# A change to a kernel

A Trainium2 kernel in Tile. Each change is traced through the code before it is run; then its result is given, and at the end why.

## The inputs

From the reference program:

~~~python
D_MODEL = 1024
BATCH = 1
SEQ = 1024
DEPTH = 1
DEC_BATCH = 1
DEC_SEQ = 64
PAST_LEN = 128
CHUNK = 64
EPS = 1e-6
ROPE_THETA = 10000.0
N_HEADS_A = 8
N_KV_A = 2
GROUP_A = N_HEADS_A // N_KV_A
HD_A = 64
D_ATT_A = N_HEADS_A * HD_A
D_KV_A = N_KV_A * HD_A
N_IDX_HEADS = 8
D_IDX = 32
D_QIDX = N_IDX_HEADS * D_IDX
IDX_SCALE = (N_IDX_HEADS * D_IDX) ** -0.5
TOPK_MAX = 256
Q_BLOCK = 128
POOL_WINDOWS = (2, 4, 8, 16)
N_POOL_GROUPS = 4
POOL_GROUP = 128
D_POOL = N_POOL_GROUPS * POOL_GROUP
POOL_HIST = 15
N_MEM = 256
N_HEADS_M = 4
HD_M = 128
D_MEM_ATT = N_HEADS_M * HD_M
N_BRANCH = 3
D_FF = -(-(8 * D_MODEL) // (3 * 256)) * 256
IN_WIDTHS = (D_ATT_A, D_KV_A, D_KV_A, D_QIDX, D_IDX, N_IDX_HEADS, D_POOL, D_MEM_ATT, N_BRANCH * D_MODEL)
D_IN = D_ATT_A + 2 * D_KV_A + D_QIDX + D_IDX + N_IDX_HEADS + D_POOL + D_MEM_ATT + N_BRANCH * D_MODEL
kernel_name = 'hybrid_dsa_pool_memory_streaming_step'
_drawn_inputs = setup_inputs
def setup_inputs(seed: int = 0) -> dict:
    key = jax.random.key(seed)
    ks = jax.random.split(key, 32)
    f32 = jnp.float32
    L = DEPTH
    def nrm(k, shape, scale):
        return jax.random.normal(k, shape, f32) * scale
    def gain(k, shape):
        return 1.0 + 0.1 * jax.random.normal(k, shape, f32)
    return {
        'x_prompt': nrm(ks[0], (BATCH, SEQ, D_MODEL), 1.0),
        'x_sample': nrm(ks[1], (DEC_BATCH, DEC_SEQ, D_MODEL), 1.0),
        'mem_prompt': nrm(ks[2], (BATCH, N_MEM, D_MODEL), 1.0),
        'cache_a_k': nrm(ks[3], (L, DEC_BATCH, PAST_LEN, N_KV_A, HD_A), 1.0),
        'cache_a_v': nrm(ks[4], (L, DEC_BATCH, PAST_LEN, N_KV_A, HD_A), 1.0),
        'cache_idx_k': nrm(ks[5], (L, DEC_BATCH, PAST_LEN, D_IDX), 1.0),
        'cache_pool': nrm(ks[6], (L, DEC_BATCH, POOL_HIST, D_POOL), 1.0),
        'cache_mem_k': nrm(ks[7], (L, DEC_BATCH, N_MEM, N_HEADS_M, HD_M), 1.0),
        'cache_mem_v': nrm(ks[8], (L, DEC_BATCH, N_MEM, N_HEADS_M, HD_M), 1.0),
        'g_mix': gain(ks[9], (L, D_MODEL)),
        'w_in': nrm(ks[10], (L, D_MODEL, D_IN), D_MODEL ** -0.5),
        'g_qa': gain(ks[11], (L, HD_A)),
        'g_ka': gain(ks[12], (L, HD_A)),
        'g_kidx': gain(ks[13], (L, D_IDX)),
        'g_qm': gain(ks[14], (L, HD_M)),
        'g_mem': gain(ks[15], (L, D_MODEL)),
        'w_mem_kv': nrm(ks[16], (L, D_MODEL, 2 * D_MEM_ATT), D_MODEL ** -0.5),
        'g_km': gain(ks[17], (L, HD_M)),
        'w_pool': nrm(ks[18], (L, N_POOL_GROUPS, POOL_GROUP, POOL_GROUP), POOL_GROUP ** -0.5),
        's_pool': gain(ks[19], (L, D_POOL)),
        'w_oa': nrm(ks[20], (L, D_ATT_A, D_MODEL), D_ATT_A ** -0.5),
        'w_ob': nrm(ks[21], (L, D_POOL, D_MODEL), D_POOL ** -0.5),
        'w_om': nrm(ks[22], (L, D_MEM_ATT, D_MODEL), D_MEM_ATT ** -0.5),
        'w_out': nrm(ks[23], (L, D_MODEL, D_MODEL), D_MODEL ** -0.5),
        'g_ffn': gain(ks[24], (L, D_MODEL)),
        'w_gate': nrm(ks[25], (L, D_MODEL, D_FF), D_MODEL ** -0.5),
        'w_up': nrm(ks[26], (L, D_MODEL, D_FF), D_MODEL ** -0.5),
        'w_down': nrm(ks[27], (L, D_FF, D_MODEL), D_FF ** -0.5),
    }
def setup_inputs(seed=0):
    import zlib
    import numpy as np
    out = dict(_drawn_inputs(seed))
    spreads = {}
    factors = {'g_qa': 4.926, 'g_qm': 8.0}
    for name, (base, spread) in spreads.items():
        noise = np.random.default_rng([zlib.crc32(name.encode()), seed]).standard_normal(out[name].shape)
        drawn = base * np.exp(spread * noise) if base else spread * noise
        out[name] = jnp.asarray(drawn.astype(out[name].dtype))
    for name, factor in factors.items():
        out[name] = (out[name] * factor).astype(out[name].dtype)
    return out
~~~

## The kernel

This version passes the check below. Parts that the changes do not touch are left out, as marked.

~~~python
from contextlib import ExitStack
import concourse.bass as bass
import concourse.tile as tile
from concourse import mybir
from concourse._compat import with_exitstack
from concourse.masks import make_identity
F32 = mybir.dt.float32
F32R = mybir.dt.float32r
AF = mybir.ActivationFunctionType
OP = mybir.AluOpType
AX = mybir.AxisListType
PSUM = bass.MemoryType.PSUM
DRAM = bass.MemoryType.DRAM
D = 1024
KT = D // 128
SEQ = 1024
DEC = 64
PAST = 128
T = SEQ + DEC
NB = 9
TS = [(b * 128, min(128, T - b * 128)) for b in range(NB)]
CH = [(0, 364), (364, 362), (726, 362)]
OCH = [(0, 384), (384, 384), (768, 320)]
SETS = [(0, 512), (512, 576)]
ACH = [(0, 256), (256, 256), (512, 288), (800, 288)]
EPS = 1e-6
HA, HDA = 8, 64
HI, DI = 8, 32
IDX_SCALE = (HI * DI) ** -0.5
NF = 2816 // 128
NP = NF // 2
NEG = -1e30
FPT, FSG = 3, 2
ACT_SEL = (3, 5, 7)
DVE_SEL = (8, 2, 4, 6)
INADM = -3.0e38
F16 = mybir.dt.float16
I32 = mybir.dt.int32
WINDOWS = (2, 4, 8, 16)
@with_exitstack
def encoder_step(ctx: ExitStack, tc: tile.TileContext, a: dict, o: list):
    nc = tc.nc
    V, A, G, PE, SP = nc.vector, nc.scalar, nc.gpsimd, nc.tensor, nc.sync
    const = ctx.enter_context(tc.tile_pool(name="const", bufs=1))
    wp = ctx.enter_context(tc.tile_pool(name="wp", bufs=1))
    wl = ctx.enter_context(tc.tile_pool(name="wl", bufs=1))
    dram = ctx.enter_context(tc.tile_pool(name="dram", bufs=1, space=DRAM))
    ps1_c = tc.tile_pool(name="ps1", bufs=1, space=PSUM)
# ... lines 49 to 51 left out
    ident = const.tile([128, 128], F32, name="ident")
    make_identity(nc, ident)
    ident_r = const.tile([128, 128], F32R, name="ident_r")
    V.tensor_copy(ident_r, ident)
    mone = const.tile([128, 1], F32, name="mone")
    V.memset(mone, -1.0)
    mhalf = const.tile([128, 8], F32, name="mhalf")
    V.memset(mhalf, -0.5)
    def bcast_row(dst, src, off, n):
        SP.dma_start(dst, bass.AP(tensor=src.tensor, offset=src.offset + off, ap=[[0, 128], [1, n]]))
    def col(name, src, n):
        t = const.tile([128, n], F32, name=name)
        SP.dma_start(t, src.rearrange("(c p) -> p c", p=128))
        return t
    def mm(dt=F32):
        return psum[0].tile([128, 512], dt, name="mm", tag="mm", bufs=n_mm[0])
    n_tr = [2]
    def tr(dt=F32):
        return psum[0].tile([128, 1024], dt, name="tr", tag="tr", bufs=n_tr[0])
    def lo_of(lo, src, hi):
        V.tensor_tensor(lo, src, hi.bitcast(F32), op=OP.subtract)
    turn = [0]
    third = [0]
    def round_hi(hi, src):
        turn[0] += 1
        if third[0] and (turn[0] % 2 or third[0] > 1):
            A.copy(hi, src)
        else:
            G.tensor_scalar(hi, src, 1.0, 1.0, op0=OP.mult, op1=OP.mult)
    def split_tiles():
        return [wl.tile([128, 1024], F32R, name=nm, tag=nm, bufs=2) for nm in ("whi", "wlo")]
    def wblock(src, shape, raw=None, hl_=None):
        n = 1
        for s in shape:
            n *= s
        letters = "abc"[:len(shape)]
        pat = f"p ({' '.join(letters)}) -> p {' '.join(letters)}"
        kw = {l: s for l, s in zip(letters, shape)}
        raw = (raw_tile() if raw is None else raw)[:, :n]
        hi, lo = [t[:, :n] for t in (hl_ or split_tiles())]
        SP.dma_start(raw.rearrange(pat, **kw), src)
        round_hi(hi, raw)
        lo_of(lo, raw, hi)
        return hi.rearrange(pat, **kw), lo.rearrange(pat, **kw)
    def matmul3(ps, pairs):
        n = len(pairs) * 3
        i = 0
        for lh, ll, rh, rl in pairs:
            for l, r in ((lh, rh), (lh, rl), (ll, rh)):
                PE.matmul(ps, l, r, start=i == 0, stop=i == n - 1)
                i += 1
    def rstd(r, ss, inv):
        G.tensor_scalar(r, ss, inv, EPS, op0=OP.mult, op1=OP.add)
        G.tensor_tensor(r, r, mhalf[:r.shape[0], :r.shape[1]], op=OP.pow)
    def transpose_split(src, n, hi, lo):
        for g in range(0, KT, 4):
            ps = mm()
            for k in range(4):
                PE.transpose(ps[:, k * 128:k * 128 + n], src[:n, (g + k) * 128:(g + k + 1) * 128], ident[:n, :n])
            pv = ps.rearrange("p (k t) -> p k t", t=128)[:, :, :n]
            A.copy(hi[:, g:g + 4], pv)
            lo_of(lo[:, g:g + 4], pv, hi[:, g:g + 4])
    def row_norm(pool, xt, n, g):
        h = pool.tile([128, D], F32, name="h", tag="h", bufs=2)
        ss = pool.tile([128, 1], F32, name="ss", tag="ss", bufs=3)
        A.activation(h[:n], xt[:n], AF.Square, accum_out=ss[:n])
        r = pool.tile([128, 1], F32, name="rs", tag="rs", bufs=3)
        rstd(r[:n], ss[:n], 1.0 / D)
        V.scalar_tensor_tensor(h[:n], xt[:n], r[:n], g[:n], op0=OP.mult, op1=OP.mult)
        return h
    def rope(pool, out, src, n, heads, hd, C, S):
        half = hd // 2
        sz = heads * hd
        t1 = pool.tile([128, 288], F32, name="rope1", tag="rope1", bufs=1)[:n, :sz].rearrange("p (h d) -> p h d", h=heads)
        t2 = pool.tile([128, 288], F32, name="rope2", tag="rope2", bufs=1)[:n, :sz].rearrange("p (h d) -> p h d", h=heads)
        V.tensor_tensor(t1, src, C[:n, None, :].to_broadcast([n, heads, hd]), op=OP.mult)
        V.tensor_tensor(t2[:, :, :half], src[:, :, half:], S[:n, None, :half].to_broadcast([n, heads, half]), op=OP.mult)
        V.tensor_tensor(t2[:, :, half:], src[:, :, :half], S[:n, None, half:].to_broadcast([n, heads, half]), op=OP.mult)
        V.tensor_tensor(out, t1, t2, op=OP.add)
    def token_major(w, b, n_out):
        t0, n = TS[b]
        ps = mm()[:n, :n_out]
        matmul3(ps, [(hh[:, k, t0:t0 + n], hl[:, k, t0:t0 + n], w[0][:, k], w[1][:, k]) for k in range(KT)])
        return ps
    def tm_weights(pool, src, n, bufs=1):
        hi = pool.tile([128, KT, n], F32R, name="tmhi", tag="tmhi", bufs=bufs)
        lo = pool.tile([128, KT, n], F32R, name="tmlo", tag="tmlo", bufs=bufs)
        step = 1024 // n
        for k0 in range(0, KT, step):
            k1 = min(KT, k0 + step)
            raw = wp.tile([128, 1024], F32, name="raw", tag="raw", bufs=3)[:, :(k1 - k0) * n]
            raw = raw.rearrange("p (k j) -> p k j", j=n)
            SP.dma_start(raw, src[:, k0:k1])
            round_hi(hi[:, k0:k1], raw)
            lo_of(lo[:, k0:k1], raw, hi[:, k0:k1])
        return hi, lo
    def chunks_of(n):
        return [(0, n)] if n <= 512 else [(0, n // 2), (n // 2, n // 2)]
    def bank_view(ps, n):
        c = chunks_of(n)
        return ps.rearrange("p (c x) -> p c x", x=512)[:, :len(c), :c[0][1]]
    def as_view(t, n):
        return t.rearrange("p (c x) -> p c x", x=chunks_of(n)[0][1])
    side_m = dram.tile([KT, 2, 128, T], F32, name="side_m")
    side_a = dram.tile([KT, 2, 128, T], F32, name="side_a")
    gate_b = dram.tile([KT, 128, T], F32, name="gate_b")
    q_a = dram.tile([T, 512], F32, name="q_a")
    q_m = dram.tile([T, 512], F32, name="q_m")
    k_t = dram.tile([128, 2, 2, SEQ + PAST + DEC], F32, name="k_t")
    v_a = dram.tile([T, 128], F32, name="v_a")
    mem_k = dram.tile([256, 512], F32, name="mem_k")
    mem_v = dram.tile([256, 512], F32, name="mem_v")
    def xrows(b):
        return a["x_prompt"][b * 128:(b + 1) * 128] if b < 8 else a["x_sample"]
    def raw_tile():
        return wp.tile([128, 1024], F32, name="raw", tag="raw", bufs=3)
    def head_norm(pool, ps, n, heads, hd, out):
        junk = pool.tile([128, 128], F32, name="hjunk", tag="hjunk", bufs=1)
        ss = pool.tile([128, heads], F32, name="hss", tag="hss", bufs=2)
        for h in range(heads):
            A.activation(junk[:n, :hd], ps[:, h * hd:(h + 1) * hd], AF.Square, accum_out=ss[:n, h:h + 1])
        r = pool.tile([128, heads], F32, name="hr", tag="hr", bufs=2)
        rstd(r[:n], ss[:n], 1.0 / hd)
        pv = ps.rearrange("p (h d) -> p h d", h=heads)
        V.tensor_tensor(out, pv, r[:n, :, None].to_broadcast([n, heads, hd]), op=OP.mult)
    def gate_block(w, xh_, xl_, ps):
        matmul3(ps, [(w[0][:, k], w[1][:, k], xh_[:, k], xl_[:, k]) for k in range(KT)])
    sel_c = tc.tile_pool(name="sel", bufs=1, side="right")
    sel = sel_c.__enter__()
    nkey = [128 * (b + 1) for b in range(8)] + [PAST + DEC]
    score = [sel.tile([128, nkey[b]], F32, name=f"score{b}") for b in range(NB)]
    hpool_c = tc.tile_pool(name="hpool", bufs=1, side="right")
    fil = hpool = hpool_c.__enter__()
    hh = hpool.tile([128, KT, T], F32R, name="hh")
    hl = hpool.tile([128, KT, T], F32R, name="hl")
    def fraw():
        return fil.tile([128, 1024], F32, name="fraw", tag="fraw", bufs=1)
    def fgate(f):
        return wblock(a["w_gates"][f], (KT, 128), fraw())
    def fps(cn):
        return psum[0].tile([128, 512], F32, name="fl", tag="fl", bufs=n_fl[0])[:, :cn]
    def fsig(w, c0, cn):
        ps = fps(cn)
        gate_block(w, hh[:, :, c0:c0 + cn], hl[:, :, c0:c0 + cn], ps)
        sg = fil.tile([128, 384], F32, name="fsg", tag="fsg", bufs=FSG)[:, :cn]
        A.activation(sg, ps, AF.Tanh, scale=0.5)
        return sg
    first = []
    ip_c = tc.tile_pool(name="idx", bufs=1)
    ip = ip_c.__enter__()
    with tc.tile_pool(name="xphase", bufs=1) as xp:
        gmix = xp.tile([128, D], F32, name="gmix")
        for b in range(NB):
            t0, n = TS[b]
            xt = xp.tile([128, D], F32, name="xt", tag="xt", bufs=2) if b % 2 else raw_tile()
# ... lines 207 to 209 left out
            junk = xp.tile([128, D], F16, name="xjunk", tag="xjunk", bufs=1)
            ss = xp.tile([128, 1], F32, name="ss", tag="ss", bufs=3)
            A.activation(junk[:n], xt[:n], AF.Square, accum_out=ss[:n])
            r = xp.tile([128, 1], F32, name="rs", tag="rs", bufs=3)
# ... lines 214 to 221 left out
    V.tensor_scalar(spool_c, spool_c, 0.5, None, op0=OP.mult)
    if True:
        cosi = ip.tile([128, NB, DI], F32, name="cosi")
        sini = ip.tile([128, NB, DI], F32, name="sini")
        SP.dma_start(cosi, a["cos_i"].rearrange("(b p) d -> p b d", p=128))
        SP.dma_start(sini, a["sin_i"].rearrange("(b p) d -> p b d", p=128))
        gk = ip.tile([128, DI], F32, name="gk")
        bcast_row(gk, a["g_kidx"], 0, DI)
        w = tm_weights(ip, a["w_idx"], 296)
        kstack = ip.tile([128, SEQ + PAST + DEC], F32R, name="kstack")
        def stack_key(src, n, c0):
            k4 = ip.tile([128, 4, DI], F32R, name="k4", tag="k4", bufs=2)
            A.copy(k4[:n, 0:2], src[:, None, :].to_broadcast([n, 2, DI]))
            V.tensor_tensor(k4[:n, 2:4], src[:, None, :].to_broadcast([n, 2, DI]),
                            k4[:n, 0:2].bitcast(F32), op=OP.subtract)
            ps = mm(F32R)
            PE.transpose(ps[:, :n], k4[:n].rearrange("p s d -> p (s d)"), ident_r[:n, :n])
            A.copy(kstack[:, c0:c0 + n], ps[:, :n])
        ck = ip.tile([128, DI], F32, name="ck")
        SP.dma_start(ck, a["cache_idx_k"])
        stack_key(ck, 128, SEQ)
        def idx_proj(b):
            t0, n = TS[b]
            ps = token_major(w, b, 296)
            junk = ip.tile([128, DI], F32, name="junk", tag="junk", bufs=1)
            ss = ip.tile([128, 1], F32, name="ss", tag="ss", bufs=2)
            A.activation(junk[:n], ps[:, 256:288], AF.Square, accum_out=ss[:n])
            r = ip.tile([128, 1], F32, name="r", tag="r", bufs=2)
            rstd(r[:n], ss[:n], 1.0 / DI)
            qk = ip.tile([128, 9, DI], F32, name="qk", tag="qk", bufs=2)
            A.copy(qk[:n, :8].rearrange("p h d -> p (h d)"), ps[:, :256])
            V.scalar_tensor_tensor(qk[:n, 8], ps[:, 256:288], r[:n], gk[:n], op0=OP.mult, op1=OP.mult)
            wv = ip.tile([128, HI], F32, name="wv", tag="wv", bufs=4)
            A.mul(wv[:n], ps[:, 288:296], IDX_SCALE)
            qr = ip.tile([128, 9, DI], F32, name="qr", tag="qr", bufs=3)
# ... lines 257 to 259 left out
        def idx_trans(b, qr, wv):
# ... lines 261 to 264 left out
            q4 = ip.tile([128, HI, 4, DI], F32R, name="q4", tag="q4", bufs=1)
# ... lines 266 to 269 left out
            qt = ip.tile([128, HI, 128], F32R, name="qt", tag="qt", bufs=2)
# ... lines 271 to 276 left out
        def idx_scores(b, qt, wv):
# ... lines 278 to 280 left out
            for h in range(HI):
                rl = ip.tile([128, 1024], F32, name="rl", tag="rl", bufs=2)
# ... lines 283 to 300 left out
    with tc.tile_pool(name="mem", bufs=1) as mp:
        gmem = mp.tile([128, D], F32, name="gmem")
        bcast_row(gmem, a["g_mem"], 0, D)
        gkm = mp.tile([128, 128], F32, name="gkm")
        bcast_row(gkm, a["g_km"], 0, 128)
        mh = mp.tile([128, KT, 256], F32R, name="mh")
        ml = mp.tile([128, KT, 256], F32R, name="ml")
# ... lines 308 to 312 left out
        for c in range(4):
            w = tm_weights(mp, a["w_mem_kv"][c], 256)
            for i in range(2):
# ... lines 316 to 319 left out
                kv = mp.tile([128, 2, 128], F32, name="kv", tag="kv", bufs=2)
# ... lines 321 to 330 left out
    bp_c = tc.tile_pool(name="bmix", bufs=1)
    bp = bp_c.__enter__()
    bh = bp.tile([128, 4, T], F32R, name="bh")
    bl = bp.tile([128, 4, T], F32R, name="bl")
    if True:
        W0 = 15 + SEQ + 15
        E_ = W0 + DEC
        phl_c = tc.tile_pool(name="phl", bufs=1)
        phl = phl_c.__enter__()
        pwh = phl.tile([128, 4, 128], F32R, name="pwh")
        pwl = phl.tile([128, 4, 128], F32R, name="pwl")
        with tc.tile_pool(name="pool", bufs=1) as pp:
            fix = pp.tile([128, 4, 16], F32, name="fix")
# ... lines 344 to 346 left out
            hc = pp.tile([128, 4, 15], F32, name="hc")
# ... lines 348 to 355 left out
            def pooled(g, ph, pl):
                for c0, cn in CH:
                    c1 = c0 + cn
                    ps = mm()[:, :cn]
                    matmul3(ps, [(pwh[:, g], pwl[:, g], ph[:, c0:c1], pl[:, c0:c1])])
                    A.activation(bh[:, g, c0:c1], ps, AF.Copy, scale=spool_c[:, g:g + 1])
                    V.scalar_tensor_tensor(bl[:, g, c0:c1], ps, spool_c[:, g:g + 1], bh[:, g, c0:c1].bitcast(F32),
                                           op0=OP.mult, op1=OP.subtract)
            wait = []
            for g, win in enumerate(WINDOWS):
                wts = [pp.tile([128, 1024], F32R, name=nm, tag=nm, bufs=1) for nm in ("uhi", "ulo")]
                wh, wlo = wblock(a["w_ub"][g], (KT, 128), None, wts)
                e = pp.tile([128, E_], F32, name="e", tag="e", bufs=1)
# ... lines 369 to 382 left out
                tails = pp.tile([16, 2, 128], F32, name="tails", tag="tails", bufs=1)
# ... lines 384 to 387 left out
                while step < win:
                    nxt = pp.tile([128, E_], F32, name="pw", tag="pw", bufs=2)
# ... lines 390 to 394 left out
                ph = phl.tile([128, T], F32R, name="ph", tag="ph", bufs=1)
                pl = phl.tile([128, T], F32R, name="pl", tag="pl", bufs=1)
# ... lines 397 to 401 left out
    with tc.tile_pool(name="qm", bufs=1) as tp:
        for half in range(2):
            w = tm_weights(tp, a["w_qm"][half], 256)
            for b in range(NB):
# ... lines 406 to 409 left out
                qn = tp.tile([128, 2, 128], F32, name="qn", tag="qn", bufs=2)
# ... lines 411 to 413 left out
    with tc.tile_pool(name="qa", bufs=1) as qp:
        cosa = qp.tile([128, NB, HDA], F32, name="cosa")
        sina = qp.tile([128, NB, HDA], F32, name="sina")
        def tables(gname, scale=None):
            SP.dma_start(cosa, a["cos_a"].rearrange("(b p) d -> p b d", p=128))
            SP.dma_start(sina, a["sin_a"].rearrange("(b p) d -> p b d", p=128))
            g1 = qp.tile([128, HDA], F32, name="g1", tag="g1", bufs=2)
            g2 = qp.tile([128, HDA], F32, name="g2", tag="g2", bufs=2)
# ... lines 422 to 430 left out
        for half in range(2):
            w = tm_weights(qp, a["w_qa"][half], 256)
            for b in range(NB):
                t0, n = TS[b]
                ps = token_major(w, b, 256)
                qn = qp.tile([128, 4, HDA], F32, name="qn", tag="qn", bufs=2)
                head_norm(qp, ps, n, 4, HDA, qn[:n])
                qr = qp.tile([128, 4, HDA], F32, name="qr", tag="qr", bufs=2)
                rope(qp, qr[:n], qn[:n], n, 4, HDA, cosa[:, b], sina[:, b])
                SP.dma_start(q_a[t0:t0 + n, half * 256:(half + 1) * 256], qr[:n].rearrange("p h d -> p (h d)"))
        def key_split(src, n):
            kd = qp.tile([128, 2, 2, 2, HDA], F32R, name="kd", tag="kd", bufs=2)
            bc = src[:, :, None, :].to_broadcast([n, 2, 2, HDA])
            A.copy(kd[:n, :, 0], bc)
            V.tensor_tensor(kd[:n, :, 1], bc, kd[:n, :, 0].bitcast(F32), op=OP.subtract)
            return kd
        def keys_t(kd, n, c0):
            ps = mm(F32R)
            for j in range(4):
                PE.transpose(ps[:, j * 128:j * 128 + n],
                             kd[:n, j // 2, j % 2].rearrange("p s d -> p (s d)"), ident_r[:n, :n])
            kt = qp.tile([128, 2, 2, 128], F32R, name="kt", tag="kt", bufs=2)
            A.copy(kt[:, :, :, :n].rearrange("p k s t -> p (k s) t"), ps.rearrange("p (j t) -> p j t", j=4)[:, :, :n])
            SP.dma_start(k_t[:, :, :, c0:c0 + n], kt[:, :, :, :n].bitcast(F32))
# ... lines 455 to 459 left out
        for b in range(NB):
            t0, n = TS[b]
            ps = token_major(w, b, 256)
            kn = qp.tile([128, 4, HDA], F32, name="qn", tag="qn", bufs=2)[:, :2]
            head_norm(qp, ps[:, :128], n, 2, HDA, kn[:n])
            kr = qp.tile([128, 4, HDA], F32, name="qr", tag="qr", bufs=2)
# ... lines 466 to 477 left out
    def fill_gate(base, dst, f0=0, f1=KT):
        for f in range(f0, f1):
            w = fgate(base + f)
            for c0, cn in CH:
                SP.dma_start(dst[f, :, c0:c0 + cn], fsig(w, c0, cn))
    def fill_ob():
        for f in range(KT):
            if f % 2 == 0:
                ow = wblock(a["w_ob"][f:f + 2].rearrange("f p k j -> p f k j"), (2, 4, 128), fraw())
            for c0, cn in CH:
                c1 = c0 + cn
                pt = fil.tile([128, 384], F32, name="fpt", tag="fpt", bufs=3)[:, :cn]
                SP.dma_start(pt, gate_b[f, :, c0:c1])
                ps = fps(cn)
                matmul3(ps, [(ow[0][:, f % 2, k], ow[1][:, f % 2, k], bh[:, k, c0:c1], bl[:, k, c0:c1]) for k in range(4)])
                V.scalar_tensor_tensor(pt, pt, 1.0, ps, op0=OP.add, op1=OP.mult)
                SP.dma_start(side_m[f, 1, :, c0:c1], pt)
    om_w, kv_p = {}, []
    def merge_bufs(src, f, c0, c1):
        t = gp.tile([128, 2, 384], F32, name="gt", tag="gt", bufs=4)[:, :, :c1 - c0]
        SP.dma_start(t, src[f, :, :, c0:c1].rearrange("s p t -> p s t"))
        return t[:, 0], t[:, 1]
    def fill_om(f, ci, other=False):
        if f not in om_w:
            raw = raw_tile()
            hi, lo = split_tiles() if f < 4 else [kv_p[0].tile([128, 1024], F32R, name=f"om{nm}{f}", tag=f"om{nm}{f}", bufs=1) for nm in "hl"]
# ... lines 504 to 507 left out
        ow = om_w[f]
        c0, cn = OCH[ci]
        c1 = c0 + cn
        gt, pin = merge_bufs(side_m, f, c0, c1)
        ps = mm()[:, :cn] if other else fps(cn)
        matmul3(ps, [(ow[0][:, f % 2, k], ow[1][:, f % 2, k], bh[:, k, c0:c1], bl[:, k, c0:c1]) for k in range(4)])
        V.scalar_tensor_tensor(gt, gt, 1.0, ps, op0=OP.add, op1=OP.mult)
        G.tensor_tensor(pin, pin, gt, op=OP.add)
        SP.dma_start(side_a[f, 1, :, c0:c1], pin)
    for c0, cn in CH:
# ... lines 518 to 522 left out
    MS = 128 ** -0.5
    if True:
        moh, mol = bh, bl
        gp_c = tc.tile_pool(name="gp", bufs=1)
        gp = gp_c.__enter__()
        with tc.tile_pool(name="matw", bufs=1) as mp:
            def mem_softmax(ps, n):
                pv = ps[:n].rearrange("p (h m) -> p h m", h=2)
                mx = mp.tile([128, 2], F32, name="mx", tag="mx", bufs=3)[:n]
                V.tensor_reduce(mx, pv, axis=AX.X, op=OP.max)
                V.tensor_scalar(mx, mx, -MS, None, op0=OP.mult)
                ex = mp.tile([128, 2, 256], F32, name="ex", tag="ex", bufs=2)[:n]
                sm = mp.tile([128, 2], F32, name="sm", tag="sm", bufs=3)[:n]
# ... lines 536 to 541 left out
            def probs_t(ex, n):
                pt = mm()
                for j in range(4):
                    PE.transpose(pt[:, j * 128:j * 128 + n], ex[:, j // 2, (j % 2) * 128:(j % 2) * 128 + 128], ident[:n, :n])
                return pt.rearrange("p (j t) -> p j t", j=4)[:, :, :n]
            def mem_tiles(ksrc, vsrc, half):
                cs = slice(half * 256, half * 256 + 256)
                kc = raw_tile()[:, :512].rearrange("p (i c) -> p i c", i=2)
                SP.dma_start(kc, ksrc[:, cs].rearrange("(i p) c -> p i c", p=128))
                vc = raw_tile()[:, :512].rearrange("p (i c) -> p i c", i=2)
                SP.dma_start(vc, vsrc[:, cs].rearrange("(i p) c -> p i c", p=128))
                pt = mm()
                for h in range(2):
                    for i in range(2):
                        PE.transpose(pt[:, h * 256 + i * 128:h * 256 + i * 128 + 128], kc[:, i, h * 128:(h + 1) * 128], ident)
                return pt, vc
            def queries(t0, n, half):
                qn = mp.tile([128, 256], F32, name="qn", tag="qn", bufs=2)[:n]
                SP.dma_start(qn, q_m[t0:t0 + n, half * 256:half * 256 + 256])
                ps = mm()
                for h in range(2):
                    PE.transpose(ps[:, h * n:(h + 1) * n], qn[:, h * 128:(h + 1) * 128], ident[:n, :n])
                return ps[:, :2 * n]
            for half in range(2):
                hs2 = slice(2 * half, 2 * half + 2)
                pt, vc = mem_tiles(mem_k, mem_v, half)
                kh = mp.tile([128, 512], F32R, name="kh", tag="kh", bufs=1)
                kl = mp.tile([128, 512], F32R, name="kl", tag="kl", bufs=1)
                A.copy(kh, pt)
                lo_of(kl, pt, kh)
                vh = mp.tile([128, 2, 256], F32R, name="vh", tag="vh", bufs=1)
                vl = mp.tile([128, 2, 256], F32R, name="vl", tag="vl", bufs=1)
                A.copy(vh, vc)
                lo_of(vl, vc, vh)
                def query_of(t):
                    ps = queries(t * 128, 128, half)
                    qh = mp.tile([128, 256], F32R, name="qh", tag="qh", bufs=2)
                    ql = mp.tile([128, 256], F32R, name="ql", tag="ql", bufs=2)
                    A.activation(qh, ps, AF.Copy, scale=gqm_c)
                    V.scalar_tensor_tensor(ql, ps, gqm_c, qh.bitcast(F32), op0=OP.mult, op1=OP.subtract)
                    return qh, ql
                def probs_of(qh, ql):
                    lg = mm()
                    for h in range(2):
                        hs = slice(h * 128, (h + 1) * 128)
                        ms = slice(h * 256, (h + 1) * 256)
                        matmul3(lg[:, ms], [(qh[:, hs], ql[:, hs], kh[:, ms], kl[:, ms])])
                    return mem_softmax(lg, 128)
                def values_of(t, ex, pp_):
                    i = t % 2
                    if i == 0:
                        pp_[:] = [mp.tile([128, 4, 256], F32R, name="ph", tag="ph", bufs=1),
                                  mp.tile([128, 4, 256], F32R, name="pl", tag="pl", bufs=1)]
# ... lines 595 to 610 left out
                def sample(t):
# ... lines 612 to 616 left out
                    if t == 2:
                        ps = queries(SEQ, 64, half)
                        qs = mp.tile([128, 128], F32, name="qss", tag="qss", bufs=1)
# ... lines 620 to 627 left out
                    if t == 6:
                        pt = probs_t(sm_[3], 64)
                        pT = mp.tile([128, 256], F32, name="pTs", tag="qn", bufs=2).rearrange("p (j t) -> p j t", j=4)
# ... lines 631 to 650 left out
    OM_ORDER = (2, 0, 1)
# ... lines 652 to 655 left out
    kv_c = tc.tile_pool(name="kvp", bufs=1)
    kT = kv_c.__enter__().tile([128, 2, 2, SEQ + PAST + DEC], F32R, name="kT")
    def load_keys(c0, c1):
        SP.dma_start(kT[:, :, :, c0:c1].bitcast(F32), k_t[:, :, :, c0:c1])
    load_keys(SEQ, SEQ + PAST + DEC)
# ... lines 661 to 664 left out
    def select(tag, tiles, on_act):
        ns = len(tiles)
        def small(name, dt=F32):
            return hpool.tile([128, ns], dt, name=f"{name}_{tag}")
        junk = hpool.tile([128, max(nkey[b] for b in tiles)], F16, name=f"junk_{tag}")
# ... lines 670 to 685 left out
        def count(bias, scale=None):
            for j, b, n, nk, k in cols:
                sc = score[b][:n]
                bj = 0.0 if bias is None else bias[:n, j:j + 1]
                sj = ssum[:n, j:j + 1]
                if on_act:
                    A.activation(junk[:n, :nk], sc, AF.Sign, bias=bj,
                                 scale=1.0 if scale is None else scale[:n, j:j + 1], accum_out=sj)
                else:
                    V.tensor_scalar(junk[:n, :nk], sc, bj, None, op0=OP.is_ge, op1=OP.add, accum_out=sj)
        def signed(b, n, j):
            V.tensor_scalar(score[b][:n], score[b][:n], sgn[:n, j:j + 1], None, op0=OP.mult)
        count(None)
        V.tensor_tensor(sgn, ssum, cut0, op=OP.is_ge)
        V.tensor_scalar(sgn, sgn, 2.0, -1.0, op0=OP.mult, op1=OP.add)
        V.tensor_tensor(cuta, sgn, cuta, op=OP.mult)
        V.tensor_tensor(cuta, cuta, cutb, op=OP.add)
# ... lines 703 to 728 left out
        V.tensor_tensor(thr, tbit.bitcast(F32), sgn, op=OP.mult)
# ... lines 730 to 748 left out
    ramp = hpool.tile([128, 1024], F16, name="ramp")
    G.iota(ramp, pattern=[[-1, 1024]], base=1024, channel_multiplier=0, allow_small_or_imprecise_dtypes=True)
# ... lines 751 to 754 left out
    ps2_c = tc.tile_pool(name="ps2", bufs=1, space=PSUM)
    psum[0] = ps2_c.__enter__()
    n_mm[0], n_fl[0] = 2, 1
    kv2_c = tc.tile_pool(name="kvp2", bufs=1, side="right")
    kvp = kv2_c.__enter__()
    kv_p.append(kvp)
    vb = kvp.tile([128, 10, 2, 2, HDA], F32R, name="vb")
    mix_d = dram.tile([KT, 128, T], F32, name="mix_d")
    mrg = [(f, cc) for f in range(KT) for cc in (3, 0)]
    aoh, aol = bh, bl
    ORDER = (0, 2, 1, 3)
    KEYS_AT = {8: (512, SEQ)}
    with tc.tile_pool(name="att", bufs=1, side="right") as ap_:
        def wide(name):
            return ap_.tile([128, 1024], F32, name=name, tag="pr", bufs=10)
# ... lines 770 to 773 left out
        for b0, b1, n in ((0, 3, 128), (3, 6, 128), (6, 8, 128), (8, 9, 128), (9, 10, 64)):
            for kv in range(2):
                vs = vf[b0 // 8][:n, b0 % 8:b0 % 8 + b1 - b0, kv * HDA:(kv + 1) * HDA]
                A.copy(vb[:n, b0:b1, kv, 0], vs)
                lo_of(vb[:n, b0:b1, kv, 1], vs, vb[:n, b0:b1, kv, 0])
        def queries_t(b):
            t0, n = TS[b]
            q = raw_tile()[:, :512].rearrange("p (h d) -> p h d", h=HA)
            ld = SP.dma_start(q[:n].rearrange("p h d -> p (h d)"), q_a[t0:t0 + n])
            if b in KEYS_AT:
                with tc.issue_after(ld.ins):
                    load_keys(*KEYS_AT[b])
            qs = ap_.tile([128, HA, 2, HDA], F32R, name="qs", tag="qs", bufs=1)
            A.copy(qs[:n, :, 0], q[:n])
            G.tensor_tensor(qs[:n, :, 1], q[:n], qs[:n, :, 0].bitcast(F32), op=OP.subtract)
            ps = tr(F32R)
            for h in range(HA):
                PE.transpose(ps[:, h * 128:h * 128 + n], qs[:n, h].rearrange("p s d -> p (s d)"), ident_r[:n, :n])
            qT = ap_.tile([128, HA, 128], F32R, name="qT", tag="qT", bufs=2)
            A.copy(qT[:, :, :n], ps.rearrange("p (h t) -> p h t", h=HA)[:, :, :n])
            return qT
        def softmax(b, kv, qT):
            n, nk, k0 = TS[b][1], nkey[b], 0 if b < 8 else SEQ
            if True:
                probs = []
                sm = ap_.tile([128, 4], F32, name="sm", tag="sm", bufs=4)[:n]
                for g in ORDER:
# ... lines 801 to 813 left out
                    mx = ap_.tile([128, 1], F32, name="mx", tag="mx", bufs=4)[:n]
# ... lines 815 to 822 left out
        def values(b, kv, probs):
            t0, n = TS[b]
            nk = nkey[b]
            blocks = [(j * 128, 128, j) for j in range(nk // 128)] if b < 8 else [(0, 128, 8), (128, 64, 9)]
            if True:
                acc = psum[0].tile([128, 512], F32, name="acc", tag="acc", bufs=1)[:, :4 * n]
                nj = len(blocks)
                for ji, (c, cn, vi) in enumerate(blocks):
                    pt = mm() if rest or mrg or ji % 3 != 2 else fps(512)
                    for i in range(4):
                        PE.transpose(pt[:cn, i * n:(i + 1) * n], probs[i][:, c:c + cn], ident[:n, :n])
                    ph = ap_.tile([128, 512], F32R, name="ph", tag="ph", bufs=3)[:cn, :4 * n]
                    pl = ap_.tile([128, 512], F32R, name="pl", tag="pl", bufs=3)[:cn, :4 * n]
                    A.copy(ph, pt[:cn, :4 * n])
                    lo_of(pl, pt[:cn, :4 * n], ph)
                    vv = vb[:cn, vi, kv].rearrange("p s d -> p (s d)")
                    for i, r in enumerate((ph, pl)):
                        PE.matmul(acc, vv, r, start=ji == 0 and i == 0, stop=ji == nj - 1 and i == 1)
                ot = ap_.tile([128, 2, 256], F32, name="ot", tag="ot", bufs=1)[:, :, :2 * n]
                A.copy(ot[0:64, 0], acc[64:128, :2 * n])
                A.copy(ot[64:128, 0], acc[0:64, 2 * n:])
                V.tensor_tensor(ot[0:64, 1], acc[0:64, :2 * n], ot[0:64, 0], op=OP.add)
                V.tensor_tensor(ot[64:128, 1], acc[64:128, 2 * n:], ot[64:128, 0], op=OP.add)
                av = ot[:, 1].rearrange("p (c t) -> p c t", c=2)
                cs = slice(kv * 2, kv * 2 + 2)
                A.copy(aoh[:, cs, t0:t0 + n], av)
                G.tensor_tensor(aol[:, cs, t0:t0 + n], av, aoh[:, cs, t0:t0 + n].bitcast(F32), op=OP.subtract)
        todo = None
        for i in range(4):
            fill_om(*rest.pop(0), other=i % 3 > 0)
        def fill(upto, n=0):
            while rest and (n > 0 or OM_ORDER.index(rest[0][1]) <= upto):
                fill_om(*rest.pop(0))
                n -= 1
        oa_w = {}
        MS_TAGS = [f"om{nm}{f}" for f in (4, 6) for nm in "hl"]
        def merge_unit(f, cc):
            if f not in oa_w:
                oa_w[f] = oa_w[f + 1] = wblock(a["w_oa"][f:f + 2].rearrange("f p k j -> p f k j"), (2, 4, 128))
            ow = oa_w[f]
            c0, cn = ACH[cc]
            tag = MS_TAGS[len(mrg) % 4]
            t = kvp.tile([128, 1024], F32, name="ms", tag=tag, bufs=1)[:, :2 * cn].rearrange("p (s t) -> p s t", s=2)
            SP.dma_start(t, side_a[f, :, :, c0:c0 + cn].rearrange("s p t -> p s t"))
            ps = fps(cn)
            matmul3(ps, [(ow[0][:, f % 2, k], ow[1][:, f % 2, k], aoh[:, k, c0:c0 + cn], aol[:, k, c0:c0 + cn]) for k in range(4)])
            V.scalar_tensor_tensor(t[:, 0], t[:, 0], 1.0, ps, op0=OP.add, op1=OP.mult)
            G.tensor_tensor(t[:, 1], t[:, 1], t[:, 0], op=OP.add)
            SP.dma_start(mix_d[f, :, c0:c0 + cn], t[:, 1])
        def merges(n):
            for _ in range(n):
                merge_unit(*mrg.pop(0))
        AFTER = {(5, 0): 1, (5, 1): 3, (4, 0): 3, (4, 1): 3, (3, 0): 3, (3, 1): 3}
        for b in (8, 6, 7, 2, 0, 1, 5, 4, 3):
            qT = queries_t(b)
            for kv in range(2):
                probs = softmax(b, kv, qT)
                if todo:
                    fill(OM_ORDER.index(min(todo[0] // 3, 2)))
                    values(*todo)
                todo = (b, kv, probs)
                fill(-1 if b != 5 else 2, 1)
                merges(AFTER.get(todo[:2], 0))
        values(*todo)
    kv2_c.__exit__(None, None, None)
# ... lines 888 to 891 left out
    yp_c = tc.tile_pool(name="yp", bufs=1, side="right")
    yp = yp_c.__enter__()
    ys = [None, yp.tile([128, KT, SETS[1][1]], F32, name="y1")]
    y_d = dram.tile([KT, 128, T], F32, name="y_d")
    mix_c, mixed = [], []
    for i in (1, 0):
        if i == 0:
            y0_c = tc.tile_pool(name="y0p", bufs=1, side="right")
            y0p = y0_c.__enter__()
            ys[0] = y0p.tile([128, KT, SETS[0][1]], F32, name="y0")
        mix_c.append(tc.tile_pool(name=f"mix{i}", bufs=1, side="right"))
        mix = mix_c[-1].__enter__()
        mixed.insert(0, [mix.tile([128, KT, SETS[i][1]], F32R, name=f"x{nm}{i}") for nm in "hl"])
    ps3_c = tc.tile_pool(name="ps3", bufs=1, space=PSUM)
    psum[0] = ctx.enter_context(ps3_c)
    n_mm[0] = 8
    for k in range(KT):
        for i, (t0, n) in enumerate(SETS):
            SP.dma_start(ys[i][:, k], a["x_t"][k][:, t0:t0 + n])
    gp_c.__exit__(None, None, None)
    row_c = tc.tile_pool(name="row", bufs=1)
    row = row_c.__enter__()
    for f in range(KT):
        sides = row.tile([128, 2, T], F32, name="side", tag="side", bufs=3)
        m0, m1 = ACH[1][0], ACH[3][0]
        SP.dma_start(sides[:, :, m0:m1], side_a[f, :, :, m0:m1].rearrange("s p t -> p s t"))
        if f % 2 == 0:
            ow = wblock(a["w_oa"][f:f + 2].rearrange("f p k j -> p f k j"), (2, 4, 128))
        for c0, c1 in ((0, m0), (m1, T)):
            SP.dma_start(sides[:, 1, c0:c1], mix_d[f, :, c0:c1])
        for cc in (2, 0, 1, 3):
            c0, cn = ACH[cc]
            c1 = c0 + cn
            gt, pin = sides[:, 0, c0:c1], sides[:, 1, c0:c1]
            if cc in (1, 2):
                ps = mm()[:, :cn]
                matmul3(ps, [(ow[0][:, f % 2, k], ow[1][:, f % 2, k], aoh[:, k, c0:c1], aol[:, k, c0:c1]) for k in range(4)])
                V.scalar_tensor_tensor(gt, gt, 1.0, ps, op0=OP.add, op1=OP.mult)
                G.tensor_tensor(pin, pin, gt, op=OP.add)
            i = int(c0 >= SETS[1][0])
            d = slice(c0 - SETS[i][0], c1 - SETS[i][0])
            A.copy(mixed[i][0][:, f, d], pin)
            lo_of(mixed[i][1][:, f, d], pin, mixed[i][0][:, f, d])
    row_c.__exit__(None, None, None)
    bp_c.__exit__(None, None, None)
    ones = yp.tile([128, 128], F32, name="ones")
    V.memset(ones, 1.0)
    def halves(i):
        t0, n = SETS[i]
        return [(t0, n // 2), (t0 + n // 2, n // 2)]
    def out_proj(i, between={}):
        t0, n = SETS[i]
        sq = y0p.tile([128, 576], F32, name="sq", tag="sq", bufs=2)
        y = ys[i]
        for f in range(KT):
            if f in between:
                between[f]()
            wo = wblock(a["w_out"][f], (KT, 128))
            for c0, cn in ([(t0, n)] if n <= 512 else halves(i)):
                c1, d0, d1 = c0 + cn, c0 - t0, c0 - t0 + cn
                ps = mm()[:, :cn]
                gate_block(wo, mixed[i][0][:, :, d0:d1], mixed[i][1][:, :, d0:d1], ps)
                V.tensor_tensor(y[:, f, d0:d1], ps, y[:, f, d0:d1], op=OP.add)
                SP.dma_start(y_d[f, :, c0:c1], y[:, f, d0:d1])
                if f == 0:
                    A.activation(sq[:, d0:d1], y[:, f, d0:d1], AF.Square)
                else:
                    s2 = y0p.tile([128, 576], F32, name="s2", tag="s2", bufs=1)[:, d0:d1]
                    A.activation(s2, y[:, f, d0:d1], AF.Square)
                    G.tensor_tensor(sq[:, d0:d1], sq[:, d0:d1], s2, op=OP.add)
        return sq
    def norm_stat(i, sq):
        n = SETS[i][1]
        starts = [min(s, n - 128) for s in range(0, n, 128)]
        pc = mm()[:, :5]
        for j, s in enumerate(starts):
            PE.matmul(pc[:, j:j + 1], sq[:, s:s + 128], ones[:, :1], start=True, stop=True)
        r = yp.tile([128, 5], F32, name="rn", tag="rn", bufs=2)[:, :len(starts)]
        V.tensor_scalar(r, pc[:, :len(starts)], 1.0 / D, EPS, op0=OP.mult, op1=OP.add)
        G.tensor_tensor(r, r, mhalf[:, :len(starts)], op=OP.pow)
        dgs = [yp.tile([128, 128], F32, name="dg", tag="dg", bufs=5) for s in starts]
# ... lines 973 to 975 left out
    def norm_rows(i, dgs, starts):
        n = SETS[i][1]
        rb = yp.tile([128, 576], F32, name="rb", tag="rb", bufs=1)
        for c0 in range(0, n, 512):
            ps = mm()
            js = [j for j in range(len(starts)) if c0 <= j * 128 < c0 + 512]
            for j in js:
# ... lines 983 to 988 left out
    def combos(pool, i):
        h = SETS[i][1] // 2
        return [[pool.tile([128, 4, h], F32R, name=f"{nm}{q}") for q in range(7)] for nm in ("hi", "lo")]
    def block_sums(i, k, rb, H, sums, b12_hl=None):
        n = SETS[i][1]
        h = n // 2
        hb = [fa.tile([128, 1024], F32, name="fr", tag="fr", bufs=2) for e in range(2)]
# ... lines 996 to 1010 left out
    def pair_product(name, p, sets, outs, finish):
        raws = []
        for e in range(2):
            raw = raw_tile() if (name == "w_up") == (p >= EARLY) else fa.tile([128, 1024], F32, name="fr", tag="fr", bufs=2)
# ... lines 1015 to 1018 left out
        def wsum(eng, x, op, z):
            t = fa.tile([128, 512], F32, name="ws", tag="ws", bufs=4)
            eng.tensor_tensor(t, x, z, op=op)
            return t
# ... lines 1023 to 1039 left out
        def banks():
            return {i: mm()[:, :SETS[i][1] // 2] for i in sets}
# ... lines 1042 to 1045 left out
        chain, side, one = banks(), banks(), banks()
        def add(t, ps):
            return lambda i: V.tensor_tensor(t[i], ps[i], t[i], op=OP.add)
# ... lines 1049 to 1057 left out
        product(one, a12, 1, True, True, add(t11, one))
        product(chain, a22, 3, False, True, lambda i: finish(i, t21[i], chain[i]))
    def direct(p, between={}):
        n = SETS[0][1]
        h = n // 2
        blocks = [[(HH[0][0][q], HH[0][1][q]) if q is not None else b12_hl for q in qs] for qs in ((0, 1), (None, 2))]
        g = fu.tile([128, 2, n], F32, name="tg", tag="tg", bufs=2)
        for name in ("w_gate", "w_up"):
            for e in range(2):
                if (name, e) in between:
                    between[name, e]()
                w = wblock(a[name][p + e * NP], (KT, 128))
                for c in range(2):
                    ps = mm()[:, :h]
                    matmul3(ps, [(w[0][:, k], w[1][:, k], blocks[c][k // 4][0][:, k % 4], blocks[c][k // 4][1][:, k % 4])
                                 for k in range(KT)])
# ... lines 1074 to 1080 left out
    def hidden(p, sets):
        def out(i, nm, bufs):
            h = SETS[i][1] // 2
            return fu.tile([128, 2, 2, h], F32, name=f"{nm}{i}", tag=f"{nm}{i}", bufs=bufs)
        g = {i: out(i, "tg", 2) for i in sets}
        def gate_last(i, t, ps):
            A.activation(t, ps, AF.Silu)
            A.activation(g[i][:, 0], g[i][:, 0], AF.Silu)
            A.activation(g[i][:, 1, 1], g[i][:, 1, 1], AF.Silu)
        pair_product("w_gate", p, sets, g, gate_last)
        v = {i: out(i, "tu", 1) for i in sets}
        def up_last(i, t, ps):
            t0, n = SETS[i]
            gi, vi = g[i], v[i]
            V.tensor_tensor(gi[:, 0], vi[:, 0], gi[:, 0], op=OP.mult)
            SP.dma_start(u_d[p][0, :, t0:t0 + n], gi[:, 0].rearrange("p c t -> p (c t)"))
            V.tensor_tensor(gi[:, 1, 0], ps, gi[:, 1, 0], op=OP.mult)
            V.tensor_tensor(gi[:, 1, 1], vi[:, 1, 1], gi[:, 1, 1], op=OP.mult)
            SP.dma_start(u_d[p][1, :, t0:t0 + n], gi[:, 1].rearrange("p c t -> p (c t)"))
        pair_product("w_up", p, sets, v, up_last)
    EARLY = 2
    turn2, pair_w = [0], []
    u_d = [dram.tile([2, 128, T], F32, name=f"u{p}") for p in range(NP)]
    sq0 = out_proj(0)
    mix_c[1].__exit__(None, None, None)
    hp0_c = tc.tile_pool(name="h0", bufs=1)
    HH = [combos(hp0_c.__enter__(), 0)]
    fa_c = tc.tile_pool(name="fa", bufs=1)
    fa = fa_c.__enter__()
    b12_c = tc.tile_pool(name="b12", bufs=1)
    b12_p = b12_c.__enter__()
    b12_hl = [b12_p.tile([128, 4, 256], F32R, name=f"b12{nm}") for nm in "hl"]
    def first_sums():
        rb = norm_rows(0, *st.pop())
        for k in range(4):
            sums = [fa.tile([128, 512], F32, name="ws", tag="ws", bufs=4) for _ in range(2)]
            block_sums(0, k, rb, HH[0], [t[:, e * 256:e * 256 + 256] for t in sums for e in range(2)], b12_hl)
    st = []
    sq1 = out_proj(1, {1: lambda: st.append(norm_stat(0, sq0)), 2: first_sums})
    st.append(norm_stat(1, sq1))
    y0_c.__exit__(None, None, None)
    mix_c[0].__exit__(None, None, None)
    hp1_c = tc.tile_pool(name="h1", bufs=1)
    HH.append(combos(hp1_c.__enter__(), 1))
    third[0] = 2
    fu_c = tc.tile_pool(name="fu0", bufs=1, side="right")
    fu = fu_c.__enter__()
    def second_sums(k, rb):
        block_sums(1, k, rb, HH[1], [fa.tile([128, 512], F32, name="ws", tag="ws", bufs=4) for e in range(4)])
    rbs = []
    direct(0, {("w_gate", 1): lambda: rbs.append(norm_rows(1, *st.pop())),
               ("w_up", 0): lambda: second_sums(0, rbs[0]), ("w_up", 1): lambda: second_sums(1, rbs[0])})
    direct(1, {("w_gate", 0): lambda: second_sums(2, rbs[0]), ("w_gate", 1): lambda: second_sums(3, rbs[0])})
    fu_c.__exit__(None, None, None)
    yp_c.__exit__(None, None, None)
    dn_c = tc.tile_pool(name="dn", bufs=1, side="right")
    dn = dn_c.__enter__()
    fu_c = tc.tile_pool(name="fu", bufs=1, side="right")
# ... lines 1139 to 1146 left out
    late_c = tc.tile_pool(name="late", bufs=1)
    late = late_c.__enter__()
    for c0, cn in CH:
        acc = [mm()[:, :cn] for f in range(KT)]
        for kb in range(NF):
            p, e = kb // 2, kb % 2
            first_kb = c0 == 0 and kb < 2
            up_, nb = (dn, 2) if first_kb else (late, 4)
            uf = up_.tile([128, 364], F32, name="uf", tag="uf", bufs=nb)[:, :cn]
            SP.dma_start(uf, u_d[p][e, :, c0:c0 + cn])
            wh, wlo = wblock(a["w_down"][kb], (KT, 128), *(() if first_kb else (
                late.tile([128, 1024], F32, name="raw2", tag="raw2", bufs=4),
                [late.tile([128, 1024], F32R, name=nm, tag=nm, bufs=4) for nm in ("wh2", "wl2")])))
            uh, ul = [up_.tile([128, 364], F32R, name=nm, tag=nm, bufs=nb)[:, :cn] for nm in ("uh", "ul")]
# ... lines 1161 to 1165 left out
        for f in range(KT):
            yt = late.tile([128, 364], F32, name="yt", tag="yt", bufs=12)[:, :cn]
# ... lines 1168 to 1172 left out
_OUTS = [(1, 1024, 1024), (1, 64, 1024), (1, 1, 1024, 2, 64), (1, 1, 1024, 2, 64), (1, 1, 1024, 32), (1, 1, 15, 512),
         (1, 1, 256, 4, 128), (1, 1, 256, 4, 128), (1, 1, 64, 2, 64), (1, 1, 64, 2, 64), (1, 1, 64, 32), (1, 1, 15, 512)]
_FLAT = [(KT, 128, T), None, (1024, 128), (1024, 128), (1024, 32), (15, 512),
         (256, 512), (256, 512), (64, 128), (64, 128), (64, 32), (15, 512)]
def _rope_tables(np, half):
    inv = np.float32(10000.0) ** (-np.arange(half, dtype=np.float32) / np.float32(half))
    pos = np.concatenate([np.arange(SEQ), PAST + np.arange(DEC), np.zeros(NB * 128 - T, np.int64)]).astype(np.float32)
    ang = pos[:, None] * inv[None, :].astype(np.float32)
    c, s = np.cos(ang), np.sin(ang)
    return np.concatenate([c, c], 1).astype(np.float32), np.concatenate([-s, s], 1).astype(np.float32)
def kernel(**inputs):
# ... lines 1184 to 1187 left out
    def cols(w, n):
        k, m = w.shape
        return w.reshape(k // 128, 128, m // n, n).transpose(2, 1, 0, 3)
# ... lines 1191 to 1216 left out
    for name, v in arr.items():
        v = np.ascontiguousarray(v)
        arrays[f"in_{name}_dram"] = v
        aps[name] = nc.dram_tensor(f"in_{name}_dram", v.shape, mybir.dt.from_np(v.dtype), kind="ExternalInput").ap()
    outs = [nc.dram_tensor(f"out_{i}_dram", s, F32, kind="ExternalOutput").ap() if s else None for i, s in enumerate(_FLAT)]
# ... lines 1222 to 1228 left out
~~~

## The check

Each version is built for the chip and then run in the instruction-level simulator with its race detector on. The run must end, and the outputs must be finite and agree with the reference within bounds. A version can fail by a data race, a semaphore race, a deadlock, NaN or inf, wrong values, a read of memory that it has not written, or a refusal by the build. The simulator fills memory that was never written with NaN and refuses most reads of bytes that still belong to an earlier tile. Tile gives a tile its slot at its first write; tiles of one tag take their slots in the order in which the code first writes them, while other ready work may be reordered; a deadlock over slots is found when the kernel is built.

## Change 1, to the kernel above

~~~diff
--- before.py
+++ after.py
@@ -760,7 +760,7 @@
     kv_p.append(kvp)
     vb = kvp.tile([128, 10, 2, 2, HDA], F32R, name="vb")
     mix_d = dram.tile([KT, 128, T], F32, name="mix_d")
-    mrg = [(f, cc) for f in range(KT) for cc in (3, 0)]
+    mrg = [(f, cc) for cc in (3, 0, 2) for f in range(KT)]
     aoh, aol = bh, bl
     ORDER = (0, 2, 1, 3)
     KEYS_AT = {8: (512, SEQ)}
@@ -857,9 +857,9 @@
         oa_w = {}
         MS_TAGS = [f"om{nm}{f}" for f in (4, 6) for nm in "hl"]
         def merge_unit(f, cc):
-            if f not in oa_w:
-                oa_w[f] = oa_w[f + 1] = wblock(a["w_oa"][f:f + 2].rearrange("f p k j -> p f k j"), (2, 4, 128))
-            ow = oa_w[f]
+            if (f, cc) not in oa_w:
+                oa_w[f, cc] = oa_w[f + 1, cc] = wblock(a["w_oa"][f:f + 2].rearrange("f p k j -> p f k j"), (2, 4, 128))
+            ow = oa_w[f, cc]
             c0, cn = ACH[cc]
             tag = MS_TAGS[len(mrg) % 4]
             t = kvp.tile([128, 1024], F32, name="ms", tag=tag, bufs=1)[:, :2 * cn].rearrange("p (s t) -> p s t", s=2)
@@ -872,7 +872,7 @@
         def merges(n):
             for _ in range(n):
                 merge_unit(*mrg.pop(0))
-        AFTER = {(5, 0): 1, (5, 1): 3, (4, 0): 3, (4, 1): 3, (3, 0): 3, (3, 1): 3}
+        AFTER = {(0, 0): 2, (0, 1): 2, (1, 0): 2, (1, 1): 2, (5, 0): 1, (5, 1): 1, (4, 0): 2, (4, 1): 2, (3, 0): 4, (3, 1): 6}
         for b in (8, 6, 7, 2, 0, 1, 5, 4, 3):
             qT = queries_t(b)
             for kv in range(2):
@@ -881,7 +881,7 @@
                     fill(OM_ORDER.index(min(todo[0] // 3, 2)))
                     values(*todo)
                 todo = (b, kv, probs)
-                fill(-1 if b != 5 else 2, 1)
+                fill(-1, {2: 3}.get(b, 2))
                 merges(AFTER.get(todo[:2], 0))
         values(*todo)
     kv2_c.__exit__(None, None, None)
@@ -911,29 +911,31 @@
     gp_c.__exit__(None, None, None)
     row_c = tc.tile_pool(name="row", bufs=1)
     row = row_c.__enter__()
+    def keep_mixed(f, c0, c1, pin):
+        i = int(c0 >= SETS[1][0])
+        d = slice(c0 - SETS[i][0], c1 - SETS[i][0])
+        A.copy(mixed[i][0][:, f, d], pin)
+        lo_of(mixed[i][1][:, f, d], pin, mixed[i][0][:, f, d])
+    c0, c1 = ACH[1][0], ACH[2][0]
     for f in range(KT):
-        sides = row.tile([128, 2, T], F32, name="side", tag="side", bufs=3)
-        m0, m1 = ACH[1][0], ACH[3][0]
-        SP.dma_start(sides[:, :, m0:m1], side_a[f, :, :, m0:m1].rearrange("s p t -> p s t"))
+        sides = row.tile([128, 3, 256], F32, name="side", tag="side", bufs=4)
+        SP.dma_start(sides[:, :2], side_a[f, :, :, c0:c1].rearrange("s p t -> p s t"))
+        SP.dma_start(sides[:, 2], mix_d[f, :, :c0])
         if f % 2 == 0:
             ow = wblock(a["w_oa"][f:f + 2].rearrange("f p k j -> p f k j"), (2, 4, 128))
-        for c0, c1 in ((0, m0), (m1, T)):
-            SP.dma_start(sides[:, 1, c0:c1], mix_d[f, :, c0:c1])
-        for cc in (2, 0, 1, 3):
-            c0, cn = ACH[cc]
-            c1 = c0 + cn
-            gt, pin = sides[:, 0, c0:c1], sides[:, 1, c0:c1]
-            if cc in (1, 2):
-                ps = mm()[:, :cn]
-                matmul3(ps, [(ow[0][:, f % 2, k], ow[1][:, f % 2, k], aoh[:, k, c0:c1], aol[:, k, c0:c1]) for k in range(4)])
-                V.scalar_tensor_tensor(gt, gt, 1.0, ps, op0=OP.add, op1=OP.mult)
-                G.tensor_tensor(pin, pin, gt, op=OP.add)
-            i = int(c0 >= SETS[1][0])
-            d = slice(c0 - SETS[i][0], c1 - SETS[i][0])
-            A.copy(mixed[i][0][:, f, d], pin)
-            lo_of(mixed[i][1][:, f, d], pin, mixed[i][0][:, f, d])
+        gt, pin = sides[:, 0], sides[:, 1]
+        ps = mm()[:, :256]
+        matmul3(ps, [(ow[0][:, f % 2, k], ow[1][:, f % 2, k], aoh[:, k, c0:c1], aol[:, k, c0:c1]) for k in range(4)])
+        V.scalar_tensor_tensor(gt, gt, 1.0, ps, op0=OP.add, op1=OP.mult)
+        keep_mixed(f, 0, c0, sides[:, 2])
+        G.tensor_tensor(pin, pin, gt, op=OP.add)
+        keep_mixed(f, c0, c1, pin)
     row_c.__exit__(None, None, None)
     bp_c.__exit__(None, None, None)
+    def second_mixed(f):
+        pin = y0p.tile([128, 576], F32, name="pin", tag="pin", bufs=3)
+        SP.dma_start(pin, mix_d[f, :, c1:])
+        keep_mixed(f, c1, T, pin)
     ones = yp.tile([128, 128], F32, name="ones")
     V.memset(ones, 1.0)
     def halves(i):
@@ -1101,7 +1103,7 @@
     EARLY = 2
     turn2, pair_w = [0], []
     u_d = [dram.tile([2, 128, T], F32, name=f"u{p}") for p in range(NP)]
-    sq0 = out_proj(0)
+    sq0 = out_proj(0, {f: lambda f=f: second_mixed(f) for f in range(KT)})
     mix_c[1].__exit__(None, None, None)
     hp0_c = tc.tile_pool(name="h0", bufs=1)
     HH = [combos(hp0_c.__enter__(), 0)]
~~~

### Trace

1. The hunks in order.
- H1: `mrg` becomes 24 pairs, in the order cc=3 for f 0..7, then cc=0, then cc=2.
- H2: `oa_w` is keyed by `(f, cc)`; this touches tags whi/wlo (2 slots) and raw (3).
- H3: `AFTER` counts change.
- H4: `fill(-1, {2: 3}.get(b, 2))` replaces `fill(-1 if b != 5 else 2, 1)`.
- H5: `row` keeps only columns 0..512, with "side" at [128,3,256] and 4 slots. `keep_mixed` and `second_mixed` are new, the latter with tag "pin" in `y0p`, [128,576], 3 slots.
- H6: `out_proj(0, ...)` calls `second_mixed(f)` before each f.

2. H3 counts: 2+2+2+2+1+1+2+2+4+6 = 24, equal to `len(mrg)`. Every unit is issued, and `mrg.pop(0)` never meets an empty list.

3. H4: is `rest` empty before the first merge? This matters because `MS_TAGS` reuses the one-slot tags omh4, oml4, omh6, oml6, and because om weights with f<4 sit in both whi/wlo slots until their last `fill_om`. A merge that took those slots while a later `fill_om` still needed them would block. The lines that build `rest` are left out, but `OM_ORDER.index(rest[0][1])` shows order by chunk; 8 f × 3 chunks gives at most 24.
- The opening loop pops 4, leaving at most 20.
- (8,0): fill 2, leaving at most 18.
- (8,1): `fill(0)` clears what remains of ci=2, leaving 16; then 2 more, leaving 14.
- (6,0) 12, (6,1) 10, (7,0) 8, (7,1) 6.
- (2,0) pops 3, leaving 3; (2,1) pops 3, leaving 0.

The first merges come after softmax(0,0), so every om reader precedes the first ms or w_oa write in program order. The count is exact, with no margin, and it holds.

4. Do the fills read `bh` before `values` overwrites it through `aoh`? Before `values(*todo)` the line `fill(OM_ORDER.index(min(todo[0] // 3, 2)))` still runs. For b=8 it clears ci=2, for b=2 ci=0, for b=5 ci=1. Dropping the forced flush at b=5 loses nothing, since the list is already empty.

5. H1 and H3: is each merge's attention input written? `values` of the previous pair runs before `merges`.
- cc=3 covers columns 800..1088, blocks 6, 7, 8. Its eight units run from (0,0) to (1,1), and values(7,1) was issued at (2,0).
- cc=0 covers 0..256, blocks 0 and 1. It starts at (5,0), just after values(1,1). Six units are gone through (4,1): 1+1+2+2.
- At (3,0), four units finish cc=0 (f=6,7) and start cc=2 (f=0,1). cc=2 covers 512..800, blocks 4, 5 and the head of 6; values(4,1) has just been issued in the same visit.
- (3,1) runs the last six.

`side_a[f, 1]` for 512..800 comes from ci=1 and ci=2, all issued by (2,1). `side_a[f, 0]` is written in left-out lines, for columns the old row loop also read.

6. H2: does a weight lose its slot early? With cc=0, f=0 runs at (5,0) and f=1 at (5,1), sharing `oa_w[0,0]`/`oa_w[1,0]`. No other printed `wblock` runs between them, and tags whi/wlo have two slots. The next pair is written after the older pair's readers in code order, so no cycle forms. The ms view is 2·288 = 576 of 1024 elements. Tags rotate over `len(mrg) % 4` (23→3, 22→2, ...), and each reuse follows the earlier `mix_d` store.

7. `values` chooses `mm() if rest or mrg or ji % 3 != 2 else fps(512)`. `mrg` is nonempty until the end of (3,1), so only the last values(3,1) uses "fl". That tile is a full bank with one slot, read before the next one. No new bank shape appears.

8. H5, first half. `c0, c1 = 256, 512`. `sides[:, :2]` is filled from `side_a` columns 256..512, and `sides[:, 2]` from `mix_d[f, :, :256]`, written by cc=0. `pin` is read after the Pool add. `keep_mixed(f, 0, 256)` gives i=0, d=0..256; the second call gives d=256..512. Together they fill `mixed[0]`, which `out_proj(0)` reads whole. Apart from `ps`, the operands are SBUF F32 and F32R at partition 0 on ScalarE, VectorE and GpSimd; GpSimd touches no PSUM.

9. H5, second half. `second_mixed` reads `c1` by closure; is it rebound before the call? Between the assignment and `out_proj(0, ...)` the printed outer code has only function definitions and simple assignments. Inside `out_proj`, `c1` is local, and the outer `for c0, cn in CH` comes much later. So c1=512. The load takes 1088−512 = 576 columns, which `pin` matches. `mix_d` 512..800 came from cc=2 and 800..1088 from cc=3: no gap. `keep_mixed(f, 512, 1088, pin)` gives i=1, d=0..576. `lambda f=f` binds each f, and f 0..7 all run.

10. Lifetimes: `mixed[1]` lives in pool mix1, `mix_c[0]`, closed after `out_proj(1)`; mix0 is `mix_c[1]`. `y0p` closes after `out_proj(1)` too, so pin is alive throughout. The fourth pin load waits for pin 0's copy and subtract, which need only earlier work. The DRAM tile `mix_d` is store-then-load in code order, which Tile orders by semaphore; the Trainium skill's DMA page says a shared queue does not order such a pair, and the completion wait does.

11. Space: `y0p` grows by 3·2304 = 6912 bytes.
- Row stage: side was 3·8704 = 26112 and is now 4·3072 = 12288, so this stage shrinks by 6912.
- With gp still open, printed gp is 4·3072 = 12288, the same as the new row.
- After mix0 closes, with h0, fa and b12 open: wp 12288, wl 16384, h0 57344, b12 8192 on the left; yp about 24064, mix1 36864, y0p 16384+4608+2304+6912 = 30208 on the right. Sum 185344 plus fa and const. fa is partly left out, so compare with the later stage that already fits: wp, wl, h0, b12, h1 64512, yp 24064 and fu0's tg 8192 give 190976 plus the same fa and const. The new stage is smaller by 5632 bytes, so it fits.

12. Forecast. The riskiest new access is the ms tile write into the om tags from (0,0) on, closed by `fill(-1, {2: 3}.get(b, 2))`, which drains `rest` to zero at (2,1). Next is the `mix_d[f, :, c1:]` load, closed by the cc=2 and cc=3 merges being complete at (3,1). The arithmetic per element is unchanged. What remains open lies in the left-out lines; the printed ones lead to a pass.

Verdict before the run: it passes the check (chance of passing: 90 in 100).

### Result

The version passed the check. It also gave the right result on a Trainium2 chip.

## Why change 1 passed

A near version deadlocked:

~~~text
DeadlockException: Deadlock detected!
Tile ms_9693 (needed by I-9694, InstDMACopy from kernel.py::866) is waiting for a slot of tag 'oml6' of pool 'kvp2' (bufs=1); all of that tag's slots are held by oml6_8563.
Tile ms_9711 (needed by I-9712, InstDMACopy from kernel.py::866) is waiting for a slot of tag 'omh6' of pool 'kvp2' (bufs=1); all of that tag's slots are held by omh6_8562.
Tile whi_9926 (needed by I-9929, InstTensorScalarPtr from kernel.py::80) is waiting for a slot of tag 'whi' (without tag= or offset=, a tile's tag is its name) of pool 'wl' (bufs=2); all of that tag's slots are held by whi_9688, whi_9799.
[cut]
~~~

From that version to this one:

~~~diff
--- before.py
+++ after.py
@@ -882,5 +882,5 @@
                     values(*todo)
                 todo = (b, kv, probs)
-                fill(-1, 2 if b in (2, 6, 7) else 1)
+                fill(-1, {2: 3}.get(b, 2))
                 merges(AFTER.get(todo[:2], 0))
         values(*todo)
~~~

The easiest place to break was the first merge. `merge_unit` writes its "ms" tile into the one-slot tags in `MS_TAGS`, which `om_w` holds until its last `fill_om`, so `rest` must be empty first. The line `fill(-1, {2: 3}.get(b, 2))` does this. Taking `rest` as at most 24 units (its building lines are left out), the opening loop leaves at most 20 and the visits from (8,0) to (2,1) leave at most 18, then 14, 12, 10, 8, 6, 3, 0; the first merges come at (0,0).

The near version's `2 if b in (2, 6, 7) else 1` leaves at most 19, then 15, 13, 11, 9, 7, 5, 3, and 2 after the fill at (0,0). Those are the f=6 and f=7 units of chunk 1, still to read the om6 weights. Meanwhile `len(mrg) % 4` gives 23→3 and 22→2, so the first merges ask for `oml6` and then `omh6`. The message names exactly these: ms_9693 waits on oml6_8563 and ms_9711 on omh6_8562. The whi_9926 wait is likely a consequence: both whi slots are held, likely by weights of stalled merges.

The deciding rule comes from the message and the stated check: a bufs=1 tag gives its next tile a slot only after the holder's last reader, and tiles of one tag are first written in code order. The ring likely closes through the one-slot tag "fl": a stalled merge's `ps` holds it until its `scalar_tensor_tensor` can read `t`, and the leftover `fill_om` calls, later in the code, need it for the matmuls that read the om6 weights.

The trace in hindsight. The forecast was right. Step 3 decided it: its drain to 0 holds on recount, and it names the tags that the near version blocks on.

Step 3 is false where it says "The count is exact, with no margin": at (0,0) the fill line still runs before `merges`, with up to 2 more pops, so two leftover units would have drained before the first "ms" write. Step 9 is loose where it says that the outer code up to `out_proj(0, ...)` has "only function definitions and simple assignments": the row loop `for f in range(KT)`, pool exits and a memset also stand there, but none of them rebinds `c1`.

Step 3 took 24 units as an upper bound because the lines building `rest` are left out; the near version's f=6 leftovers agree with 24. Step 11 rested on left-out parts of fa; the build settles that space fits. The pass and the chip result settle the step 9 doubt over `c1` and the `mix_d` columns.

To carry over. When new tiles reuse one-slot tags held by a queue of deferred work, run the drain count visit by visit and check that the queue is empty, including the fill in the same visit, before the first reuse.
